# A change to a kernel

A Trainium2 kernel in raw Bass. Each change is traced through the code before it is run; then its result is given, and at the end why.

## The inputs

From the reference program:

~~~python
D_MODEL = 1024
BATCH = 1
SEQ = 512
DEPTH = 1
GRID_W = 64
PLE_DIM = 256
ATT_HEADS = 8
ATT_KV_HEADS = 2
HEAD_DIM = 128
Q_BLOCK = 128
ROPE_THETA = 10000.0
DN_HEADS = 8
DN_DK = 128
DN_DV = 128
CONV_K = 5
CHUNK = 64
EPS = 1e-6
ATT_W = ATT_HEADS * HEAD_DIM
KV_W = ATT_KV_HEADS * HEAD_DIM
DN_KW = DN_HEADS * DN_DK
DN_VW = DN_HEADS * DN_DV
IN_SIZES = (ATT_W, KV_W, KV_W, ATT_W,
            DN_KW, DN_KW, DN_VW, 2 * DN_HEADS, 2 * DN_HEADS, DN_VW,
            D_MODEL, D_MODEL)
IN_W = ATT_W + 2 * KV_W + ATT_W + 2 * DN_KW + DN_VW + 4 * DN_HEADS + DN_VW + 2 * D_MODEL
DEPTH_2 = 2
N_MIXERS = 2
SB_HEADS = 16
SB_HEAD_DIM = D_MODEL // SB_HEADS
DIFF_HEADS = 8
DIFF_HEAD_DIM = D_MODEL // (2 * DIFF_HEADS)
DIFF_V_DIM = 2 * DIFF_HEAD_DIM
ROPE_THETA_2 = 500000.0
ROT_DIM = DIFF_HEAD_DIM // 4
D_FF = -(-8 * D_MODEL // (3 * 256)) * 256
NEG_INF = -1e30
N_SB = (DEPTH_2 + 1) // 2
N_DIFF = DEPTH_2 // 2
_drawn_inputs = setup_inputs
def setup_inputs(seed=0):
    out = dict(first_inputs(seed))
    for name, value in second_inputs(seed + 1).items():
        if name != "x":
            out[name + "_2"] = value
    return out
def setup_inputs(seed=0):
    import zlib
    import numpy as np
    out = dict(_drawn_inputs(seed))
    spreads = {}
    factors = {'q_norm': 8.0,
     'k_norm': 8.0,
     'dn_norm': 3.491,
     'norm_post': 3.733,
     'ple_norm': 4.334,
     'attn_norm_2': 4.256,
     'q_norm_2': 8.0,
     'k_norm_2': 8.0,
     'lambda_q1_2': 4.366,
     'lambda_k1_2': 3.401,
     'lambda_q2_2': 3.251,
     'lambda_k2_2': 8.0,
     'sub_norm_2': 146.119,
     'ffn_norm_2': 4.393}
    for name, (base, spread) in spreads.items():
        noise = np.random.default_rng([zlib.crc32(name.encode()), seed]).standard_normal(out[name].shape)
        drawn = base * np.exp(spread * noise) if base else spread * noise
        out[name] = __import__('jax').numpy.asarray(drawn.astype(out[name].dtype))
    for name, factor in factors.items():
        out[name] = (out[name] * factor).astype(out[name].dtype)
    return out
~~~

## The kernel

This version passes the check below. Parts that the changes do not touch are left out, as marked.

~~~python
import math
from contextlib import ExitStack
import numpy as np
import concourse.bass as bass
from concourse import mybir
F32 = mybir.dt.float32
F32R = mybir.dt.float32r
I32 = mybir.dt.int32
ALU = mybir.AluOpType
ACT = mybir.ActivationFunctionType
AX_X = mybir.AxisListType.X
S = 512
KT = 8
EPS = 1e-6
FFN_TILES = 22
FFN_HALF = 11
LAM_INIT = 0.8 - 0.6 * math.exp(-0.3)
MAGIC = 12582912.0
TWO_PI = 2.0 * math.pi
PI_A = 6.28125
PI_B = 2029.0 / 2 ** 20
# ... lines 22 to 28 stand in the diff
               ("ffn1", 8), ("q_norm", 1), ("k_norm", 1), ("dn_norm", 1), ("sub_norm", 1), ("q2", 1), ("k2", 1),
               ("conv", 120), ("a_log", 16), ("dt_bias", 16), ("lq1", 64), ("lk1", 64), ("lq2", 64), ("lk2", 64),
               ("invf", 1)):
    VECS[_n] = (_at, _w)
    _at += _w
NVEC = _at
class Queue:
    def __init__(self, sem):
        self.sem, self.n, self.items, self.waited = sem, 0, [], {}
    def wait(self, *toks):
        for t in toks:
            if t is None:
                continue
            if isinstance(t, (list, tuple)) and not isinstance(t, Tok):
                self.wait(*t)
                continue
            if self.waited.get(id(t.sem), 0) < t.value:
                self.waited[id(t.sem)] = t.value
                self.items.append(("wait", t.sem, t.value))
    def do(self, fn, *after):
        self.wait(*after)
        self.n += 1
        self.items.append(("inc", fn, self.sem, 1))
        return Tok(self.sem, self.n)
# ... lines 53 to 58 stand in the diff
        self.items.append(("inc", fn, line.sem, 16))
        return Tok(line.sem, line.n)
    def emit(self, eng):
        for it in self.items:
            if it[0] == "wait":
                eng.wait_ge(it[1], it[2])
            elif it[0] == "inc":
                it[1](eng).then_inc(it[2], it[3])
            else:
                it[1](eng)
class Tok:
    def __init__(self, sem, value):
        self.sem, self.value = sem, value
class Line:
    def __init__(self, sem):
        self.sem, self.n = sem, 0
class Slot:
    def __init__(self, ap):
        self.ap, self.free = ap, ()
class Ring:
    def __init__(self, aps):
        self.slots, self.i = [Slot(a) for a in aps], -1
    def ready(self):
        return any(s.free is not None for s in self.slots)
    def next(self):
        for _ in self.slots:
            self.i += 1
            s = self.slots[self.i % len(self.slots)]
            if s.free is not None:
                break
        assert s.free is not None, "taken before it was given back"
        free, s.free = s.free, None
        return s, free
def build(nc, wstream, wba, consts, vecs, cossin, pos, xT, pT, outT):
    ctx = ExitStack()
    with ctx:
        def sb(name, shape, dt=F32):
            return ctx.enter_context(nc.sbuf_tensor(name, shape, dt))
        def sem(name):
            return ctx.enter_context(nc.semaphore(name))
        PE, DV, AC, PO, SP = (Queue(sem(n)) for n in ("pe", "dve", "act", "pool", "sp"))
        NRAW, NSPL = 2, 2
        raw = sb("raw", [128, NRAW, 2048])
        spl = sb("spl", [128, NSPL, 2, 2048], F32R)
        x = sb("x", [128, KT, S])
        hh = sb("hh", [128, KT, S], F32R)
        hl = sb("hl", [128, KT, S], F32R)
        cst = sb("cst", [128, len(CONST_NAMES), 128])
# ... lines 107 to 114 stand in the diff
        psum = [ctx.enter_context(nc.psum_tensor(f"ps{i}", [128, S], F32)) for i in range(8)]
        def A(i, n=None):
            return arena[:, i, :] if n is None else arena[:, i:i + n, :]
        def R(i):
            return arena_r[:, i, :]
        C = {n: cst[:, i, :] for i, n in enumerate(CONST_NAMES)}
        def V(name, j=0, n=1):
            a = VECS[name][0] + j
            return vec[:, a:a + n]
        eps = small[:, 0:1]
        lam_n = small[:, 1:2]
        sm_at = [2]
        def cols(n):
            a = sm_at[0]
            sm_at[0] += n
            assert sm_at[0] <= 640
            return small[:, a:a + n]
        def tt(q, out, a, b, op, *after):
            return q.do(lambda e: e.tensor_tensor(out, a, b, op), *after)
        def ts(q, out, a, s1, s2, op0, op1, *after):
            if s2 is None:
                return q.do(lambda e: e.tensor_scalar(out, a, s1, None, op0), *after)
            return q.do(lambda e: e.tensor_scalar(out, a, s1, s2, op0, op1), *after)
        def stt(out, a, s1, b, op0, op1, *after):
            return DV.do(lambda e: e.scalar_tensor_tensor(out=out, in0=a, scalar=s1, in1=b, op0=op0, op1=op1),
                         *after)
        def act(out, a, func, *after, **kw):
            return AC.do(lambda e: e.activation(out, a, func, **kw), *after)
        def copy(q, out, a, *after):
# ... lines 144 to 150 stand in the diff
            f = lambda e: e.transpose(out, in_, C["ident"])
            return PE.do(f, *after) if inc else PE.raw(f, *after)
        def split(hi, lo, src, *after):
            t = DV.do(lambda e: e.tensor_copy(hi, src), *after)
            return tt(DV, lo, src, hi.bitcast(F32), ALU.subtract, t)
        l_c = Line(sem("l_c"))
        t_c = [SP.dma(lambda e: e.dma_start(cst[:, :, :], consts), l_c),
               SP.dma(lambda e: e.dma_start(vec[:, :], vecs), l_c)]
        l_x = Line(sem("l_x"))
        t_x = SP.dma(lambda e: e.dma_start(x[:, :, :], xT), l_x)
        wb = A(38, 2).rearrange("p a b -> p (a b)")
        wbr = arena_r[:, 38:40, :].rearrange("p a b -> p (a b)")
        wb_raw, wb_hi, wb_lo = wb[:, 0:256], wbr[:, 256:512], wbr[:, 512:768]
        t_wb = SP.dma(lambda e: e.dma_start(wb_raw, wba), l_x)
# ... lines 165 to 170 stand in the diff
            name=nc.get_next_instruction_name(), act_func_set_id=SET_LN_EXP)))
        n_pairs = wstream.shape[0]
        lines = [Line(sem(f"l_w{i}")) for i in range(NRAW)]
        dma_tok, split_tok = {}, {}
        raw_free = [()] * NRAW
        spl_free = [()] * NSPL
        def load_pair(p):
            i = p % NRAW
            dma_tok[p] = SP.dma(lambda e: e.dma_start(raw[:, i, :], wstream[p]), lines[i], raw_free[i])
        def split_pair(p):
            if p >= n_pairs:
# ... lines 182 to 185 left out
            for a in range(2):
                c = slice(a * 1024, a * 1024 + 1024)
                last = split(spl[:, j, 0, c], spl[:, j, 1, c], raw[:, i, c])
# ... lines 189 to 195 left out
        def block():
# ... lines 197 to 201 left out
            c = slice(b * 128, b * 128 + 128)
            return spl[:, j, 0, c], spl[:, j, 1, c], split_tok[p], b == 15, j
        lanes = {}
        def spawn(lane, gen):
            lanes.setdefault(lane, []).append(gen)
        def step():
            for lane in list(lanes):
# ... lines 209 to 214 left out
        def drain(*names):
            n = 0
            while any(lanes.get(k) for k in (names or list(lanes))):
                step()
                n += 1
                assert n < 100000
# ... lines 221 to 227 left out
        def gemm(a, K, done, ks=None):
            slot, free = main.next()
            PE.wait(free)
# ... lines 231 to 244 left out
        def gemm_tok(a, done):
# ... lines 246 to 251 left out
            for tb in range(4):
# ... lines 253 to 255 left out
                PE.wait(free)
# ... lines 257 to 291 left out
        def norm_to(a, gain, acc, tmp, rs, bank, srcs_tok, pre=None, squared=None):
# ... lines 293 to 311 left out
        X = [x[:, k, :] for k in range(KT)]
# ... lines 313 to 324 left out
        def rope_gen(key, slot, tok, dst, wcol, ones_m, n, rot_m, cosv, sinv, tmp_ring, aux_ring, after=()):
            tmp, tfree = tmp_ring.next()
            t_, sq, rs = tmp.ap
            t1 = act(sq, slot.ap, ACT.Square, tok, tfree)
            t2 = act(t_, slot.ap, ACT.Identity, tok, after, scale=wcol)
# ... lines 330 to 332 left out
            t3 = mm(b.ap, ones_m, sq, True, True, t1, free)
            t4, t4r = rstd_from(b.ap, rs, n, t3)
            b.free = (t4r,)
            b2, free = aux_ring.next()
            t5 = mm(b2.ap, rot_m, t_, True, True, t2, free)
            t6 = tt(PO, t_, t_, cosv, ALU.mult, t5, t2, after)
            t7 = tt(DV, sq, b2.ap, sinv, ALU.mult, t5, t3, after)
            b2.free = (t7,)
            t8 = tt(DV, t_, t_, sq, ALU.add, t6, t7)
            t9 = tt(DV, dst, t_, rs, ALU.mult, t8, t4)
# ... lines 343 to 350 left out
        def v_done(tb, slot, tok):
            t = copy(AC if tb % 2 else DV, vtok[:, tb, :], slot.ap[:, 0:256], tok)
# ... lines 353 to 357 left out
        def g3(c):
            return c.rearrange("p (t n) -> p t n", t=4)
        gcol, beta, neg_eg, edec, graw = (cols(64) for _ in range(5))
        gt0, gt1 = cols(64), cols(64)
        eglast = cols(64)
        bankg = Slot(side[3])
        tok = None
        for tb in range(4):
            o = bankg.ap[:, tb * 32:tb * 32 + 32]
            c = slice(tb * 128, tb * 128 + 128)
            for k in range(KT):
                wh, wl = wb_hi[:, k * 32:k * 32 + 32], wb_lo[:, k * 32:k * 32 + 32]
                mm(o, hh[:, k, c], wh, k == 0 and tb == 0, False, h.tok[k], t_wbs, inc=False)
                mm(o, hh[:, k, c], wl, False, False, inc=False)
                tok = mm(o, hl[:, k, c], wh, False, k == 7, inc=k == 7)
# ... lines 373 to 375 left out
        t1 = act(g3(beta), db, ACT.Exp, tok, scale=-1.0)
        t1 = ts(DV, beta, beta, 1.0, None, ALU.add, None, t1)
        t_beta = DV.do(lambda e: e.reciprocal(beta, beta), t1)
        tl = None
        for tb in range(4):
            tl = tt(DV, g3(gt0)[:, tb, :], da[:, tb, :], V("dt_bias", 0, 16), ALU.add, tok, t_const, t1)
        t2 = act(gt1, gt0, ACT.Abs, tl)
        t2 = act(gt1, gt1, ACT.Exp, t2, scale=-1.0)
        t2 = act(gt1, gt1, ACT.Ln, t2, bias=1.0)
        t3 = stt(gt0, gt0, 0.0, gt1, ALU.max, ALU.add, t2)
        alog = cols(16)
        t4 = act(alog, V("a_log", 0, 16), ACT.Exp, t_const)
        for tb in range(4):
            t5 = stt(g3(graw)[:, tb, :], g3(gt0)[:, tb, :], -1.0, alog, ALU.mult, ALU.mult, t3, t4)
        step()
        bankc = Slot(side[4])
        cum = bankc.ap[:, 0:64].rearrange("p (t n) -> p t n", t=4)
        for tb in range(4):
            mm(cum[:, tb, 0:8], C["tri_u"], g3(graw)[:, tb, 0:8], tb == 0, False, t5, inc=False)
            mm(cum[:, tb, 8:16], C["tri_l"], g3(graw)[:, tb, 8:16], False, False, inc=False)
        t6 = mm(bankc.ap[:, 128:192], C["ones"], graw, False, True)
        t_gcol = copy(DV, gcol, bankc.ap[:, 0:64], t6)
        t7 = act(neg_eg, bankc.ap[:, 0:64], ACT.Exp, t6, t_gcol)
        t_neg = ts(DV, neg_eg, neg_eg, -1.0, None, ALU.mult, None, t7)
        t8 = tt(DV, edec, bankc.ap[:, 128:192], gcol, ALU.subtract, t_gcol, t6, t7)
        t_edec = act(edec, edec, ACT.Exp, t8)
        step()
# ... lines 403 to 409 stand in the diff
        ring_s = Ring([side[3], side[4]])
        ring_t = Ring([side[1], side[2]])
        ring_o = Ring([side[0], side[5]])
        ring_s.slots[0].free = (t_gT,)
        ring_s.slots[1].free = (t7, t8)
        ring_o.slots[0].free = nb.free
        p_ring = Ring([X[0], X[1], X[2]])
        for s in p_ring.slots:
            s.free = (t_x_dead,)
        pt_ring = Ring([x[:, 3:7, :], A(32, 4)])
        pt_ring.slots[0].free = (t_x_dead,)
        sil = Ring([A(36), A(37)])
# ... lines 422 to 425 left out
        def gqa_head(hd):
            g = hd // 4
            pt, pfree = pt_ring.next()
            tpt = []
            for qb in range(4):
                s, free = ring_s.next()
                t = mm(s.ap, qT[hd][:, qb * 128:qb * 128 + 128], kT[g], True, True,
                       free, q_tok[f"q{hd}"], q_tok[f"k{g}"])
# ... lines 434 to 436 left out
                tm = DV.do(lambda e, a=s.ap, m=m: e.tensor_reduce(m, a, AX_X, ALU.max, negate=True), t)
                p, free2 = p_ring.next()
                te = act(p.ap, s.ap, ACT.Exp, tm, free2, bias=m, accum_out=su)
                s.free = (te, tm)
                tr1 = DV.do(lambda e, su=su, rr=rr: e.reciprocal(rr, su), te)
                tp = ts(DV, p.ap, p.ap, rr, None, ALU.mult, None, tr1)
                yield
                b, free3 = ring_t.next()
                for kb in range(4):
                    t = tr(b.ap[:, kb * 128:kb * 128 + 128], p.ap[:, kb * 128:kb * 128 + 128], tp, free3,
                           inc=kb == 3)
                p.free = (t,)
                tc = copy(DV if qb % 2 else AC, pt.ap[:, :, qb * 128:qb * 128 + 128],
                          b.ap.rearrange("p (k q) -> p k q", k=4), t, pfree)
                b.free = (tc,)
                tpt.append(tc)
                yield
            o, free = ring_o.next()
            for kb in range(4):
                t = mm(o.ap, vtok[:, kb, g * 128:g * 128 + 128], pt.ap[:, kb, :], kb == 0, kb == 3,
                       tpt, free, v_tok[kb], inc=kb == 3)
            pt.free = (t,)
            while hd not in ua_tok:
                yield
            t = tt(DV, ua[hd], ua[hd], o.ap, ALU.mult, t, ua_tok[hd])
            o.free = (t,)
            att_done[hd] = t
        def att_all():
            for hd in range(8):
                yield from gqa_head(hd)
        def silu_done(dst, toks, i):
            def done(slot, tok):
                b, free = sil.next()
                t = sigmoid_(b.ap, slot.ap, tok, free)
                t = tt(DV, dst, slot.ap, b.ap, ALU.mult, t)
# ... lines 472 to 475 left out
        ring_t.slots[0].free = aux.slots[0].free
        ring_t.slots[1].free = aux.slots[1].free
        pt_ring.slots[1].free = rope_tmp.slots[0].free + rope_tmp.slots[1].free
        sil.slots[0].free = rope_tmp.slots[1].free
        sil.slots[1].free = rope_tmp.slots[1].free
        spawn("att", att_all())
        for i in range(8):
            gemm(h, KT, silu_done(ua[i], ua_tok, i))
        for i in range(8):
            gemm(h, KT, silu_done(ud[i], ud_tok, i))
        drain("att")
# ... lines 487 to 502 stand in the diff
        obank = Slot(side[5])
        for s, t in zip(prep_banks.slots, (ring_o.slots[0].free, ring_t.slots[0].free, ring_t.slots[1].free)):
            s.free = t
        for s, t in zip(scan_banks.slots, (ring_s.slots[0].free, ring_s.slots[1].free)):
            s.free = t
        obank.free = ring_o.slots[1].free
        obank_free = [obank.free]
        conv_in = {}
        prep_done = {}
        dn_tok = {}
        def conv_evict(i):
            def done(slot, tok):
                p, free = pads.next()
                t = copy(AC, p.ap[:, 2:514], slot.ap, tok, free, t_pad)
# ... lines 517 to 521 left out
        def conv_gen(i):
            p, t = conv_in[i]
            while not acc_ring.ready():
                yield
            a, free = acc_ring.next()
            w = lambda j: V("conv", i * 5 + j)
            t = ts(DV, a.ap, p.ap[:, 0:512], w(0), None, ALU.mult, None, t, free)
            for j in range(1, 5):
                t = stt(a.ap, p.ap[:, j:j + 512], w(j), a.ap, ALU.mult, ALU.add, t)
            p.free = (t,)
            t = sigmoid_(e_tile, a.ap, t, e_free[0])
            t = tt(DV, a.ap, a.ap, e_tile, ALU.mult, t)
            e_free[0] = t
            conv_out[i] = (a, t)
            if i < 16:
                while (i % 8) not in keep_of:
                    yield
                kp, kfree = keep_of[i % 8]
                if i < 8:
                    dst, dfree = q_tile, q_free[0]
                else:
                    dst, dfree = kp.ap["k"], kfree
                ta = act(e_tile, a.ap, ACT.Square, t, e_free[0])
                yield
                b, bfree = prep_banks.next()
                tb_ = mm(b.ap, C["ones"], e_tile, True, True, ta, bfree)
                tc, tcr = rstd_from(b.ap, e_tile, 1, tb_)
                b.free = (tcr,)
                td = stt(dst, a.ap, 128.0 ** -0.5 if i < 8 else 1.0, e_tile, ALU.mult, ALU.mult, tc, t, dfree)
                e_free[0] = td
                a.free = (td,)
                qk_tok[i] = td
            else:
                yield
        keep_of, qk_tok = {}, {}
        g4 = lambda ap: ap.rearrange("p (c n) -> p c n", c=4)
        bc4 = lambda m: m.unsqueeze(1).to_broadcast([128, 4, 128])
        def prep_gen(hd):
            while not keep.ready():
                yield
            keep_of[hd] = keep.next()
            kp, kfree = keep_of[hd]
            K = kp.ap
            while hd + 8 not in qk_tok or hd not in qk_tok:
                yield
            tq, tk = qk_tok[hd], qk_tok[hd + 8]
            kt_, qt_ = g4(K["k"]), g4(q_tile)
            bk, f = prep_banks.next()
            for c in range(4):
                t = tr(bk.ap[:, c * 128:c * 128 + 128], kt_[:, c, :], tk, f, inc=c == 3)
            last = []
            for d in range(2):
                for c in range(4):
                    tkd = ts(DV, g4(K[f"kd{d}"])[:, c, :], g4(bk.ap)[:, c, :],
                             g3(edec)[:, c, d * 8 + hd:d * 8 + hd + 1], None, ALU.mult, None, t, gate_tok, kfree)
            bk.free = (tkd,)
            yield
            while hd + 16 not in conv_out:
                yield
            a, ta = conv_out[hd + 16]
            bv, f = prep_banks.next()
            for c in range(4):
                t = tr(bv.ap[:, c * 128:c * 128 + 128], g4(a.ap)[:, c, :], ta, f, inc=c == 3)
            a.free = (t,)
            tv = copy(AC, K["v"], bv.ap, t, kfree)
            bv.free = (tv,)
            yield
            bkk, f = prep_banks.next()
            for c in range(4):
                mm(bkk.ap[:, c * 128:c * 128 + 128], kt_[:, c, :], kt_[:, c, :], c == 0, c == 3, f, inc=False)
            bkq, f = prep_banks.next()
# ... lines 593 to 670 stand in the diff
        st_tok = [None, None]
        rv_free = [(), ()]
        on_free = [()]
        def scan_gen(hd):
            while hd not in prep_done:
                yield
            kp, _ = keep_of[hd]
            K = kp.ap
            pre = prep_done[hd]
            first = True
            tS, tSr = [None, None], [(), ()]
            tvn, trd = [None, None], [rv_free[0], rv_free[1]]
            tU = [None, None]
            for s in range(4):
                cs = (s, 3 - s)
                tr_ = [None, None]
                for d in range(2):
                    c = cs[d]
                    col = d * 8 + hd
                    r = rv[:, d, 0, :]
                    if s == 0:
                        continue
                    b, f = scan_banks.next()
                    t = mm(b.ap[:, 0:128], g4(K["k"])[:, c, :], st[:, d, s % 2, :], True, True, tS[d], f)
                    tr_[d] = stt(r, b.ap[:, 0:128], g3(neg_eg)[:, c, col:col + 1], g4(K["v"])[:, c, :], ALU.mult,
                                 ALU.add, t, tU[d], gate_tok)
                    b.free = (tr_[d],)
                yield
                for d in range(2):
                    c = cs[d]
                    col = d * 8 + hd
                    rhs = g4(K["v"])[:, c, :] if s == 0 else rv[:, d, 0, :]
                    b, f = scan_banks.next()
                    t = mm(b.ap[:, 0:128], g4(K[f"X{d}"])[:, c, :], rhs, True, True, tr_[d], f, pre)
                    tvn[d] = act(rv[:, d, 1, :], b.ap[:, 0:128], ACT.Identity, t, trd[d], tU[d],
                                 scale=g3(beta)[:, c, col:col + 1])
                    b.free = (tvn[d],)
                    tU[d] = t
                if s > 0:
                    for d in range(2):
                        c = cs[d]
                        oc = obank.ap[:, c * 128:c * 128 + 128]
                        mm(oc, st[:, d, s % 2, :], g4(K[f"qe{d}"])[:, c, :], False, False, tS[d], inc=False)
                yield
                for d in range(2):
                    c = cs[d]
                    oc = obank.ap[:, c * 128:c * 128 + 128]
                    to = mm(oc, rv[:, d, 1, :], g4(K[f"AT{d}"])[:, c, :], first, False, tvn[d], obank_free[0])
                    first = False
                    trd[d] = to
                    if s < 3:
                        b, f = scan_banks.next()
                        t = mm(b.ap[:, 0:128], g4(K[f"kd{d}"])[:, c, :], rv[:, d, 1, :], True, True, tvn[d], f)
                        trd[d] = t
                        nxt = st[:, d, (s + 1) % 2, :]
                        if s == 0:
                            tS[d] = copy(DV, nxt, b.ap[:, 0:128], t, st_tok[d])
                        else:
                            e0 = (d * 8 + hd) * 4 + c
                            tS[d] = stt(nxt, st[:, d, s % 2, :], eglast[:, e0:e0 + 1], b.ap[:, 0:128], ALU.mult,
                                        ALU.add, t, tS[d])
                        b.free = (tS[d],)
                yield
            rv_free[0], rv_free[1] = trd
# ... lines 735 to 737 left out
            t1 = act(sq_, obank.ap, ACT.Square, to, on_free[0])
            t2 = act(o_, obank.ap, ACT.Identity, to, on_free[0], scale=V("dn_norm"))
            obank_free[0] = (t1, t2)
            yield
            b, f = scan_banks.next()
            t3 = mm(b.ap, C["ones"], sq_, True, True, t1, f)
            t4, t4r = rstd_from(b.ap, sq_, 128, t3)
            b.free = (t4r,)
            t5 = tt(DV, o_, o_, sq_, ALU.mult, t4, t2)
            t6 = tt(DV, ud[hd], ud[hd], o_, ALU.mult, t5, ud_tok[hd])
            on_free[0] = t6
            dn_tok[hd] = t6
        for hd in range(8):
            spawn("prep", prep_gen(hd))
            spawn("scan", scan_gen(hd))
            for j in (1, 0, 2):
                while not pads.ready():
# ... lines 755 to 761 stand in the diff
        yA, yD = Act_(TR(16, 8), TR(0, 8)), Act_(TR(24, 8), TR(8, 8))
        halves = Ring([R(38), R(39)])
        def split_in_place(a, src, k, *after):
            b, free = halves.next()
            t = DV.do(lambda e: e.tensor_copy(b.ap, src[k]), free, *after)
            t = tt(DV, a.lo[k], src[k], b.ap.bitcast(F32), ALU.subtract, t)
            a.tok[k] = copy(AC, a.hi[k], b.ap.bitcast(F32), t)
            b.free = (a.tok[k],)
        for k in range(KT):
            split_in_place(yA, ua, k, t_all)
        gates = Ring([A(32), A(33), A(34)])
        prod = Ring([A(35), A(36)])
        gate_of = {}
        def gate_done(slot, tok):
            b, free = gates.next()
            gate_of["g"] = (b, sigmoid_(b.ap, slot.ap, tok, free, t_all))
            slot.free = (gate_of["g"][1],)
        mix_a = {}
        def y_att_done(m):
            def done(slot, tok):
                b, t = gate_of["g"]
                mix_a[m] = tt(DV, X[m], slot.ap, b.ap, ALU.mult, tok, t, t_all)
                b.free = slot.free = (mix_a[m],)
            return done
        for m in range(KT):
            gemm(h, KT, gate_done)
            gemm(yA, KT, y_att_done(m))
            split_in_place(yD, ud, m, t_all)
        t_ya = main.slots[main.i % 2].free
        mix = Act_(TR(16, 8), TR(0, 8))
        def y_dn_done(m):
            def done(slot, tok):
                b, t = gate_of["g"]
                p, free = prod.next()
                t = tt(DV, p.ap, slot.ap, b.ap, ALU.mult, tok, t, free, t_all)
                b.free = slot.free = (t,)
                t = tt(DV, X[m], X[m], p.ap, ALU.add, t, mix_a[m])
                p.free = (mix.put(m, X[m], t, t_ya),)
# ... lines 800 to 805 left out
        t_yd = main.slots[main.i % 2].free
        ones_bank = Slot(side[0])
        ones_bank.free = t_all
        t_x = SP.dma(lambda e: e.dma_start(x[:, :, :], xT), l_x, t_mix)
        pin = A(12, 2)
        t_p = SP.dma(lambda e: e.dma_start(pin, pT), l_x, t_yd)
        pa = Act_(TR(8, 2), TR(10, 2))
        y = T(24, 8)
# ... lines 814 to 850 left out
        gates2.slots[0].free = gates2.slots[1].free = (x_tok[KT - 1],)
# ... lines 852 to 885 left out
        def stage_end():
            return (Tok(DV.sem, DV.n), Tok(AC.sem, AC.n), Tok(PO.sem, PO.n), Tok(PE.sem, PE.n))
# ... lines 888 to 943 left out
        l_out = Line(sem("l_out"))
# ... lines 945 to 960 left out
        def stick_head(m, b):
# ... lines 962 to 964 left out
            slot, tq, tk = qk_of[m]
# ... lines 966 to 970 left out
            for kb in (3, 2, 1, 0):
# ... lines 972 to 980 left out
                t1 = stt(sp.ap[:, 0:n], za, 0.0, ea, ALU.max, ALU.add, t, spf)
                e.free = (t1,)
                t1 = tt(PO, sp.ap[:, 0:128], sp.ap[:, 0:128], C["strict_u"], ALU.mult, t1)
                yield
                mm(z.ap[:, 0:128], C["ident"], C["neg_ge"], False, False, t1, inc=False)
                t2 = mm(za, C["neg_tri_l"], sp.ap[:, 0:n], False, kb == 3)
                if kb < 3:
                    t2 = mm(z.ap[:, 128:n], C["neg_ones"], su.ap[:, kb * 128 + 128:S], False, True, tsum)
                    if kb:
                        t3 = tt(PO, su.ap[:, kb * 128 + 128:S], su.ap[:, kb * 128 + 128:S], sp.ap[:, 128:n],
# ... lines 991 to 999 left out
                t4 = mm(o.ap[:, kb * 128:S], v8[:, kb, c], w.ap[:, 0:n], kb == 3, kb == 0, tw,
# ... lines 1001 to 1031 left out
        halves.slots[0].free = halves.slots[1].free = t0
# ... lines 1033 to 1062 left out
        t1 = DV.do(lambda e: e.tensor_tensor_reduce(kk[:, 64:128], V("lq2", 0, 64), V("lk2", 0, 64), 1.0, 0.0,
# ... lines 1064 to 1090 left out
        def diff_head(m):
# ... lines 1092 to 1096 left out
            for qb in range(4):
# ... lines 1098 to 1101 left out
                for j in range(2):
                    b, f = sbk.next()
                    r = slice(64 * j, 64 * j + 64)
                    mm(b.ap[:, 0:n], q_[r, qb * 128:n], k_[r, 0:n], True, False, f, q_tok["q", m], q_tok["k", m],
                       inc=False)
# ... lines 1107 to 1122 left out
                for kb in range(qb + 1):
                    t2 = tr(b.ap[:, kb * 128:kb * 128 + 128], p1[:, kb * 128:kb * 128 + 128], t, f, inc=kb == qb)
# ... lines 1125 to 1132 left out
            for kb in range(4):
                t = mm(o.ap[:, kb * 128:S], v8[:, kb, m * 128:m * 128 + 128], at.ap[:, kb, kb * 128:S], kb == 0,
                       kb == 3, f, [o_tok[m, qb] for qb in range(4)], vt_tok[kb, m // 2], inc=kb == 3)
            at.free = (t,)
            tn, tf = onr.next()
            t1 = act(tn.ap[1], o.ap, ACT.Square, t, tf)
            t2 = act(o8[m], o.ap, ACT.Identity, t, t_subw, scale=subw)
            o.free = (t1, t2)
            yield
            b, f = tbk.next()
            t3 = mm(b.ap, C["ones"], tn.ap[1], True, True, t1, f)
            t4, t4r = rstd_from(b.ap, tn.ap[1], 128, t3)
            b.free = (t4r,)
            t = tt(DV, o8[m], o8[m], tn.ap[1], ALU.mult, t2, t4)
# ... lines 1147 to 1151 left out
        for m in range(8):
# ... lines 1153 to 1156 left out
            for nm, wc, dst in (("q", q2w, slot_.ap[0]), ("k", V("k2"), slot_.ap[1])):
                def done(bk, tok, nm=nm, wc=wc, dst=dst, free_=free_, m=m):
                    spawn("rope", rope_gen((nm, m), bk, tok, dst, wc, C["blk64"], 64, C["rot_b"], cos2, sin2,
# ... lines 1160 to 1166 left out
        halves.slots[0].free = halves.slots[1].free = t0
        for k in range(KT):
            split_in_place(oB, o8, k, o_tok[k], t0)
        sq_bufs = (A(24), [A(25), A(26)], A(27))
        out_proj(oB)
        ffn(1)
        SP.wait(Tok(l_out.sem, l_out.n))
        block_ = ctx.enter_context(nc.Block())
        block_.sync(SP.emit)
        block_.tensor(PE.emit)
        block_.vector(DV.emit)
        block_.scalar(AC.emit)
        block_.gpsimd(PO.emit)
def shape_constants():
    i = np.arange(128)
    one = lambda m: m.astype(np.float32)
    r, c = i[:, None], i[None, :]
    m = {"ident": one(r == c), "ones": np.ones((128, 128), np.float32), "blk64": one(r // 64 == c // 64),
         "rot_a": one((c == r + 1) & (r % 2 == 0)) - one((r == c + 1) & (c % 2 == 0)),
         "rot_b": one((c == r + 8) & (r % 64 < 8)) - one((r == c + 8) & (c % 64 < 8)),
# ... lines 1187 to 1196 stand in the diff
    ang = np.concatenate([(t // 64).astype(np.float32)[:, None] * inv, (t % 64).astype(np.float32)[:, None] * inv], 1)
    cs = np.stack([np.repeat(np.cos(ang), 2, axis=1).T, np.repeat(np.sin(ang), 2, axis=1).T], axis=1)
    inv2 = np.zeros((128, 1), np.float32)
    f2 = (np.float32(500000.0) ** (-np.arange(0, 16, 2, dtype=np.float32) / np.float32(16))).astype(np.float32)
    for b in (0, 8, 64, 72):
        inv2[b:b + 8, 0] = f2
    return np.ascontiguousarray(cst), np.ascontiguousarray(cs.astype(np.float32)), inv2
def lay_out(a):
    out = []
    blocks = []
    def fm(w, c0, n=1, k0=0, k1=None):
        k1 = w.shape[0] // 128 if k1 is None else k1
        for m in range(n):
            for k in range(k0, k1):
                blocks.append(w[k * 128:k * 128 + 128, c0 + m * 128:c0 + m * 128 + 128])
                if len(blocks) == 16:
                    out.append(np.concatenate(blocks, axis=1))
                    blocks.clear()
    def tm(w, c0, n):
        assert not blocks
        for j in range(n):
            out.append(w[:, c0 + j * 256:c0 + j * 256 + 256].reshape(8, 128, 256).transpose(1, 0, 2).reshape(128, 2048))
# ... lines 1219 to 1224 left out
    for hd in range(8):
        for j in (1, 0, 2):
            fm(w, 2560 + 1024 * j + 128 * hd)
# ... lines 1228 to 1236 left out
    for i in range(2):
# ... lines 1238 to 1243 left out
        for half in range(2):
            for k in range(FFN_HALF * half, FFN_HALF * half + FFN_HALF):
# ... lines 1246 to 1251 left out
def vectors(a, inv2):
# ... lines 1253 to 1256 left out
    col = lambda w: w.reshape(8, 128).T
# ... lines 1258 to 1297 left out
~~~

## The check

Each version is built for the chip and then run in the instruction-level simulator with its race detector on. The run must end, and the outputs must be finite and agree with the reference within bounds. A version can fail by a data race, a semaphore race, a deadlock, NaN or inf, wrong values, a read of memory that it has not written, or a refusal by the build. The simulator fills memory that was never written with NaN and refuses most reads of bytes that still belong to an earlier tile. The race detector takes semaphore waits and drains, with what follows from them, as order. Queue order serves between TensorE's matmuls and transposes, except in the row-tile case below; on another engine it does not order a compute instruction's write after an earlier compute instruction's read, whatever the distance. It also counts as data races, when nothing orders them, two engines on one PSUM bank and 32-partition quadrant, reads included; two matmuls from different row tiles of one tiling mode into one bank and quadrant; and two Pool instructions in which different Q7 cores both read or both write the same 16 partitions, the cores being counted from each operand's start partition. A wait on an engine's compute instruction covers its earlier compute instructions. Most reads of SBUF or PSUM bytes last written under another tensor's name are refused, padding included.

## Change 1, to the kernel above

~~~diff
--- before.py
+++ after.py
@@ -22,7 +22,7 @@
 PI_C = TWO_PI - PI_A - PI_B
 SET_LN_EXP = 6
 CONST_NAMES = ["ident", "ones", "blk64", "rot_a", "rot_b", "tri_u", "tri_l", "neg_tri_l", "neg_ones",
-               "strict_u", "neg_ge", "neg64"] + [f"lf{s}" for s in range(7)] + [f"lb{s}" for s in range(7)]
+               "strict_u", "neg_ge", "neg64", "lev01", "lev23", "lev4i"]
 VECS = {}
 _at = 0
 for _n, _w in (("norm_pre", 8), ("norm_post", 8), ("ple_norm", 8), ("attn0", 8), ("attn1", 8), ("ffn0", 8),
@@ -53,6 +53,12 @@
     def raw(self, fn, *after):
         self.wait(*after)
         self.items.append(("raw", fn))
+    def mark_last(self):
+        kind, fn = self.items[-1]
+        assert kind == "raw"
+        self.n += 1
+        self.items[-1] = ("inc", fn, self.sem, 1)
+        return Tok(self.sem, self.n)
     def dma(self, fn, line, *after):
         self.wait(*after)
         line.n += 16
@@ -107,8 +113,10 @@
         vec = sb("vec", [128, NVEC])
         pad = sb("pad", [128, 2, 520])
         small = sb("small", [128, 640])
-        gT = sb("gT", [16, S])
-        NA = 40
+        gTh = sb("gTh", [16, S], F32R)
+        gTl = sb("gTl", [16, S], F32R)
+        ident_r = sb("ident_r", [128, 128], F32R)
+        NA = 41
         with nc.sbuf_tensor("arena", [128, NA, S], F32) as arena:
             pass
         arena_r = sb("arena_r", [128, NA, S], F32R)
@@ -144,7 +152,7 @@
             if q is AC:
                 return AC.do(lambda e: e.activation(out, a, ACT.Copy), *after)
             return q.do(lambda e: e.tensor_copy(out, a), *after)
-        def mm(out, lhsT, rhs, start, stop, *after, inc=True):
+        def mm(out, lhsT, rhs, start, stop, *after, inc=True, tile=False):
             f = lambda e: e.matmul(out, lhsT, rhs, start=start, stop=stop, skip_group_check=True)
             return PE.do(f, *after) if inc else PE.raw(f, *after)
         def tr(out, in_, *after, inc=True):
@@ -165,6 +173,7 @@
         t_cs = SP.dma(lambda e: e.dma_start(A(12, 2), cossin), l_x)
         t_const = t_c[-1]
         t_load = t_cs
+        t_idr = copy(DV, ident_r[:, :], C["ident"], t_const)
         t_pad = DV.do(lambda e: e.memset(pad[:, :, :], 0.0))
         t_eps = DV.do(lambda e: e.memset(eps, EPS))
         AC.raw(lambda e: e.add_instruction(mybir.InstLoadActFuncSet(
@@ -403,7 +412,7 @@
         bankt = Slot(side[3])
         for tb in range(4):
             t9 = tr(bankt.ap[0:16, tb * 128:tb * 128 + 128], g3(gcol)[:, tb, :], t_gcol, t1, tl, inc=tb == 3)
-        t_gT = copy(DV, gT[:, :], bankt.ap[0:16, :], t9)
+        t_gT = split(gTh[:, :], gTl[:, :], bankt.ap[0:16, :], t9)
         gate_tok = (t_gcol, t_beta, t_neg, t_edec, t_gT)
         for i in range(8):
             gemm(h, KT, proj_rope(f"q{i}", qT[i], qw))
@@ -487,16 +496,26 @@
         t_att_last = [att_done[i] for i in range(8)]
         dead = (t_att_last, [s.free for s in p_ring.slots], [s.free for s in pt_ring.slots],
                 [s.free for s in sil.slots])
-        free_tiles = [A(i) for i in range(16)] + [A(i) for i in range(32, 40)] + X
+        free_tiles = [A(i) for i in range(16)] + [A(i) for i in range(32, 41)] + X
         it = iter(free_tiles)
         keep = Ring([{k: next(it) for k in ("k", "v", "X0", "X1", "AT0", "AT1", "qe0", "qe1", "kd0", "kd1")}
                      for _ in range(2)])
-        lev = [{k: next(it) for k in ("B", "C", "M", "T")} for _ in range(2)]
+        LD, LG, LTA = next(it), next(it), next(it)
+        LM = LG
+        LB = [next(it), next(it)]
+        n32 = lambda ap: ap.rearrange("p (g n) -> p g n", n=32)
+        n64 = lambda ap: ap.rearrange("p (g n) -> p g n", n=64)
+        hB, hM, hC0, hC1, hT, hX = (n32(t[:, a:a + 256]) for t in (next(it), next(it), next(it)) for a in (0, 256))
+        TA, M64 = n64(LTA), n64(LM)
+        t_zero = PO.do(lambda e: e.memset(LTA, 0.0), dead)
+        for s in keep.slots:
+            for k in ("X0", "X1"):
+                t_zero = PO.do(lambda e, a=s.ap[k]: e.memset(a, 0.0), dead)
         acc_ring = Ring([next(it), next(it)])
         e_tile, q_tile = next(it), next(it)
         for s in keep.slots + acc_ring.slots:
             s.free = dead
-        e_free, q_free, lev_free = [dead], [dead], [dead, dead]
+        e_free, q_free, lev_free = [dead], [dead], [(dead, t_zero)]
         pads = Ring([pad[:, i, :] for i in range(2)])
         prep_banks = Ring([side[0], side[1], side[2]])
         scan_banks = Ring([side[3], side[4]])
@@ -593,78 +612,150 @@
             for c in range(4):
                 tkq = mm(bkq.ap[:, c * 128:c * 128 + 128], kt_[:, c, :], qt_[:, c, :], c == 0, c == 3, tq, f,
                          inc=c == 3)
+            lf = lev_free[0]
             tX = [None, None]
+            tB = [None, None]
             for d in range(2):
-                L, lf = lev[d], lev_free[d]
                 col = d * 8 + hd
                 bg_, f = prep_banks.next()
-                tg = mm(bg_.ap, C["ident"][0:16, col:col + 1].to_broadcast([16, 128]), gT[:, :], True, True, f,
-                        gate_tok)
-                t1 = act(L["M"], bg_.ap, ACT.Exp, tg, lf)
+                one_col = ident_r[0:16, col:col + 1].to_broadcast([16, 128])
+                mm(bg_.ap, one_col, gTh[:, :], True, False, f, gate_tok, t_idr, inc=False)
+                tg = mm(bg_.ap, one_col, gTl[:, :], False, True)
+                t1 = act(LG, bg_.ap, ACT.Exp, tg, lf, tX[0])
                 for c in range(4):
-                    t2 = ts(DV, g4(L["C"])[:, c, :], g4(bg_.ap)[:, c, :], g3(gcol)[:, c, col:col + 1], 0.0,
-                            ALU.subtract, ALU.min, tg, t1, lf)
+                    t2 = ts(DV, g4(LD)[:, c, :], g4(bg_.ap)[:, c, :], g3(gcol)[:, c, col:col + 1], 0.0,
+                            ALU.subtract, ALU.min, tg, t1, lf, tX[0])
                 bg_.free = (t1, t2)
                 edge = 127 if d == 0 else 0
                 e0 = (d * 8 + hd) * 4
-                t3 = copy(PO, eglast[:, e0:e0 + 4], g4(L["M"])[:, :, edge], t1)
-                t4 = tt(PO, K[f"qe{d}"], q_tile, L["M"], ALU.mult, t1, tq, kfree)
-                t5 = act(L["C"], L["C"], ACT.Exp, t2)
-                t6 = tt(PO, g4(L["C"]), g4(L["C"]), bc4(C["tri_u" if d == 0 else "tri_l"]), ALU.mult, t5)
-                t7 = tt(DV, K[f"AT{d}"], bkq.ap, L["C"], ALU.mult, t6, tkq, kfree)
+                t3 = copy(PO, eglast[:, e0:e0 + 4], g4(LG)[:, :, edge], t1)
+                t4 = tt(PO, K[f"qe{d}"], q_tile, LG, ALU.mult, t1, tq, kfree)
+                t5 = act(LD, LD, ACT.Exp, t2)
+                t6 = tt(PO, g4(LD), g4(LD), bc4(C["tri_u" if d == 0 else "tri_l"]), ALU.mult, t5)
+                t7 = tt(DV, K[f"AT{d}"], bkq.ap, LD, ALU.mult, t6, tkq, kfree)
                 for c in range(4):
-                    t8 = stt(g4(L["B"])[:, c, :], g4(bkk.ap)[:, c, :], g3(beta)[:, c, col:col + 1],
-                             g4(L["C"])[:, c, :], ALU.mult, ALU.mult, t6, tkq, lf)
+                    t8 = stt(g4(LB[d])[:, c, :], g4(bkk.ap)[:, c, :], g3(beta)[:, c, col:col + 1],
+                             g4(LD)[:, c, :], ALU.mult, ALU.mult, t6, tkq, lf)
                 tX[d] = (t3, t4, t7, t8)
+                for b in range(4):
+                    r = slice(32 * b, 32 * b + 32)
+                    tB[d] = copy(DV, hB[r, 4 * d:4 * d + 4, :], g4(LB[d])[r, :, r], t8, lf)
                 yield
             q_free[0] = (tX[0], tX[1])
             bkk.free = bkq.free = (tX[0], tX[1])
-            Tt, Xt = [None, None], [None, None]
-            for s in range(7):
-                tM, tC = [None, None], [None, None]
-                for d in range(2):
-                    L = lev[d]
-                    m = C[("lf" if d == 0 else "lb") + str(s)]
-                    tC[d] = tt(PO, g4(L["C"]), g4(L["B"]), bc4(m), ALU.mult, tX[d], Tt[d], Xt[d])
-                yield
-                for d in range(2):
-                    L = lev[d]
-                    b, f = prep_banks.next()
+            def level_mask(s):
+                src = C[("lev01", "lev23", "lev4i")[s // 2]][:, 64 * (s % 2):64 * (s % 2) + 64]
+                return src.rearrange("p (d n) -> p d n", d=2).unsqueeze(2).to_broadcast([128, 2, 4, 32])
+            d4 = lambda ap: ap.rearrange("p (d c) n -> p d c n", d=2)
+            hC = (hC0, hC1)
+            tCs = [tt(PO, d4(hC[s]), d4(hB), level_mask(s), ALU.mult, tB, lf) for s in range(2)]
+            idc = C["lev4i"][:, 64:96].unsqueeze(1).to_broadcast([128, 8, 32])
+            tXc = tt(DV, hX, idc, hC0, ALU.subtract, tCs[0], lf)
+            tTc = DV.do(lambda e: e.transpose(hT.rearrange("p g n -> p (g n)"), hX.rearrange("p g n -> p (g n)")),
+                        tXc, lf)
+            for s in range(1, 5):
+                yield
+                b, f = prep_banks.next()
+                bb = n32(b.ap[:, 0:256])
+                first = True
+                for g in range(8):
+                    for q in range(4):
+                        r = slice(32 * q, 32 * q + 32)
+                        t = mm(bb[r, g, :], hC[s % 2][r, g, :], hT[r, g, :], True, True, f, tCs[s % 2], tTc,
+                               inc=g == 7 and q == 3)
+                if s < 4:
+                    n = (s + 1) % 2
+                    tCs[n] = tt(PO, d4(hC[n]), d4(hB), level_mask(s + 1), ALU.mult, t if s > 1 else None, tXc)
+                tM = copy(AC, hM, bb, t, lf)
+                b.free = (tM,)
+                yield
+                b, f = prep_banks.next()
+                bb = n32(b.ap[:, 0:256])
+                for g in range(8):
+                    for q in range(4):
+                        r = slice(32 * q, 32 * q + 32)
+                        t = mm(bb[r, g, :], hM[r, g, :], hX[r, g, :], True, True, f, tM, tXc, inc=g == 7 and q == 3)
+                tXc = tt(DV, hX, hX, bb, ALU.subtract, t)
+                b.free = (tXc,)
+                tTc = DV.do(lambda e: e.transpose(hT.rearrange("p g n -> p (g n)"),
+                                                  hX.rearrange("p g n -> p (g n)")), tXc)
+            tE = []
+            for d in range(2):
+                for q in range(4):
+                    r = slice(32 * q, 32 * q + 32)
+                    tE.append(copy(AC, g4(K[f"X{d}"])[r, :, r], hX[r, 4 * d:4 * d + 4, :], tXc, kfree, lf))
+                a = 2 * d
+                for q in range(a, a + 2):
+                    r = slice(32 * q, 32 * q + 32)
+                    tE.append(copy(DV, TA[r, 4 * d:4 * d + 4, 32 * (q - a):32 * (q - a) + 32],
+                                   hT[r, 4 * d:4 * d + 4, :], tTc, lf))
+            yield
+            b, f = prep_banks.next()
+            bb = n32(b.ap[:, 0:256])
+            sd = lambda d, u: (2 * u + d, 2 * u + 1 - d)
+            for d in range(2):
+                for u in range(2):
+                    sr, ds = (slice(32 * q, 32 * q + 32) for q in sd(d, u))
                     for c in range(4):
-                        rhs = C["ident"] if s == 0 else g4(L["T"])[:, c, :]
-                        t = mm(b.ap[:, c * 128:c * 128 + 128], g4(L["C"])[:, c, :], rhs, c == 0, c == 3,
-                               tC[d], Tt[d], f, inc=c == 3)
-                    if s == 0:
-                        Tt[d] = tt(DV, g4(L["T"]), bc4(C["ident"]), g4(b.ap), ALU.subtract, t, tX[d])
-                        Xt[d] = tt(DV, g4(K[f"X{d}"]), bc4(C["ident"]), g4(L["C"]), ALU.subtract, tC[d], kfree, t)
-                        b.free = (Tt[d],)
-                    else:
-                        tM[d] = copy(AC, L["M"], b.ap, t, Tt[d], Xt[d])
-                        b.free = (tM[d],)
-                yield
-                if s == 0:
-                    continue
-                for d in range(2):
-                    L, XX = lev[d], K[f"X{d}"]
-                    if s < 6:
-                        b, f = prep_banks.next()
-                        for c in range(4):
-                            t = mm(b.ap[:, c * 128:c * 128 + 128], g4(XX)[:, c, :], g4(L["M"])[:, c, :], c == 0,
-                                   c == 3, tM[d], Xt[d], f, inc=c == 3)
-                        Tn = tt(DV, L["T"], L["T"], b.ap, ALU.subtract, t)
-                        b.free = (Tn,)
-                    b, f = prep_banks.next()
+                        t = mm(bb[ds, 4 * d + c, :], g4(LB[d])[sr, c, ds], hT[sr, 4 * d + c, :], True, True, f, tTc,
+                               tX[d], inc=c == 3 and u == 1, tile=True)
+                q = AC if d == 0 else DV
+                for u in range(2):
+                    ds = slice(32 * sd(d, u)[1], 32 * sd(d, u)[1] + 32)
+                    tM = copy(q, hM[ds, 4 * d:4 * d + 4, :], bb[ds, 4 * d:4 * d + 4, :], t)
+                if d == 0:
+                    tM0 = tM
+            b.free = (tM0, tM)
+            yield
+            b, f = prep_banks.next()
+            bb = n32(b.ap[:, 0:256])
+            for d in range(2):
+                for u in range(2):
+                    sr, ds = (slice(32 * q, 32 * q + 32) for q in sd(d, u))
                     for c in range(4):
-                        t = mm(b.ap[:, c * 128:c * 128 + 128], g4(L["M"])[:, c, :], g4(XX)[:, c, :], c == 0,
-                               c == 3, tM[d], Xt[d], f, inc=c == 3)
-                    Xt[d] = tt(DV, XX, XX, b.ap, ALU.subtract, t)
-                    b.free = (Xt[d],)
-                    if s < 6:
-                        Tt[d] = Tn
-                    yield
+                        g = 4 * d + c
+                        mm(bb[sr, g, :], hM[ds, g, :], hX[ds, g, :], True, True, f, tM0, tM, inc=False, tile=True)
+                        if u == d:
+                            mm(bb[ds, g, :], hX[ds, g, :], hM[ds, g, :], True, True, inc=False, tile=True)
+            t = PE.mark_last()
+            tN = []
             for d in range(2):
-                lev_free[d] = (Xt[d], Tt[d], tX[d])
-            prep_done[hd] = (Xt, tX, tv, tkd, tk)
+                for u in range(2):
+                    sr, ds = (slice(32 * q, 32 * q + 32) for q in sd(d, u))
+                    tN.append(ts(DV, g4(K[f"X{d}"])[sr, :, ds], bb[sr, 4 * d:4 * d + 4, :], -1.0, None, ALU.mult,
+                                 None, t, tE))
+                    if u == d:
+                        lc = slice(32 * d, 32 * d + 32)
+                        tN.append(ts(DV, TA[ds, 4 * d:4 * d + 4, lc], bb[ds, 4 * d:4 * d + 4, :], -1.0, None,
+                                     ALU.mult, None, t, tE))
+            b.free = tuple(tN)
+            yield
+            b, f = prep_banks.next()
+            bb = n64(b.ap)
+            half = (slice(0, 64), slice(64, 128))
+            for d in range(2):
+                sr, ds = half[d], half[1 - d]
+                for c in range(4):
+                    t = mm(bb[ds, 4 * d + c, :], g4(LB[d])[sr, c, ds], TA[sr, 4 * d + c, :], True, True, f, tN, tE,
+                           inc=c == 3, tile=True)
+                tM = copy(AC if d == 0 else DV, M64[ds, 4 * d:4 * d + 4, :], bb[ds, 4 * d:4 * d + 4, :], t, lf)
+                if d == 0:
+                    tM0 = tM
+            b.free = (tM0, tM)
+            yield
+            b, f = prep_banks.next()
+            bb = n64(b.ap)
+            for d in range(2):
+                sr, ds = half[d], half[1 - d]
+                for c in range(4):
+                    g = 4 * d + c
+                    t = mm(bb[sr, g, :], M64[ds, g, :], g4(K[f"X{d}"])[ds, c, ds], True, True, f, tM0, tM,
+                           inc=c == 3, tile=True)
+                tN.append(ts(DV, g4(K[f"X{d}"])[sr, :, ds], bb[sr, 4 * d:4 * d + 4, :], -1.0, None, ALU.mult, None,
+                             t))
+            b.free = (tN[-1], tN[-2])
+            lev_free[0] = (tN[-1], tN[-2], tX[0], tX[1], tTc)
+            prep_done[hd] = (tN, tX, tv, tkd, tk, tE)
         st = sb("st", [128, 2, 2, 128])
         rv = sb("rv", [128, 2, 2, 128])
         on_t = sb("on_t", [128, 2, S])
@@ -755,7 +846,7 @@
                     step()
                 gemm(h, KT, conv_evict(8 * j + hd))
         drain()
-        t_all = [list(dn_tok.values()), prep_done[7][0], prep_done[7][1], rv_free, on_free,
+        t_all = [list(dn_tok.values()), prep_done[7][0], prep_done[7][1], rv_free, on_free, prep_done[7][5],
                  keep.slots[0].free, keep.slots[1].free]
         T = lambda a, n: [A(a + i) for i in range(n)]
         TR = lambda a, n: [R(a + i) for i in range(n)]
@@ -1187,10 +1278,14 @@
          "tri_u": one(r <= c), "tri_l": one(r >= c), "neg_tri_l": -one(r >= c),
          "neg_ones": -np.ones((128, 128), np.float32), "strict_u": one(r < c), "neg_ge": -1e30 * one(r >= c),
          "neg64": -1e30 * one((r < 64) & (c < 64))}
-    for s in range(7):
+    lev = []
+    for s in range(5):
         w = 1 << s
-        f = one((r // (2 * w) == c // (2 * w)) & (r % (2 * w) < w) & (c % (2 * w) >= w))
-        m[f"lf{s}"], m[f"lb{s}"] = f, f.T
+        f = one((r // (2 * w) == c // (2 * w)) & (r % (2 * w) < w) & (c % (2 * w) >= w))[:32, :32]
+        lev.append(np.tile(np.concatenate([f, f.T], axis=1), (4, 1)))
+    lev.append(np.tile(np.concatenate([np.eye(32), np.zeros((32, 32))], axis=1).astype(np.float32), (4, 1)))
+    for n, j in (("lev01", 0), ("lev23", 2), ("lev4i", 4)):
+        m[n] = np.concatenate([lev[j], lev[j + 1]], axis=1)
     cst = np.stack([m[n].astype(np.float32) for n in CONST_NAMES], axis=1)
     t = np.arange(S)
     inv = (np.float32(10000.0) ** (-np.arange(32, dtype=np.float32) / np.float32(32))).astype(np.float32)
~~~

### Trace

1. The hunks in order.
- Constants: the fourteen masks `lf*`/`lb*` become `lev01`, `lev23`, `lev4i`.
- `Queue.mark_last` turns the last raw item into an incrementing one.
- `gT` becomes `gTh`/`gTl` (F32R), `ident_r` is added, and `NA` goes from 40 to 41.
- `mm` gains `tile`, and `ident_r` is copied by DV.
- `t_gT` becomes a `split`.
- The `lev` tiles become LD, LG (= LM), LTA, LB[0..1] and six half tiles. Pool memsets zero LTA and the X tiles, and `lev_free` has one entry.
- `prep_gen`: the 128-wide inversion becomes 32-wide levels, then 32 to 64, then 64 to 128, on `prep_banks`.
- `t_all` gains `prep_done[7][5]`.
- The host masks are rebuilt.

2. Space and tiles. `CONST_NAMES` goes from 26 to 15 entries, 11 × 512 = 5632 bytes saved per partition. Added are 2048 (arena), 2048 (second gT) and 512 (ident_r) = 4608 bytes. `free_tiles` holds 16 + 9 + 8 = 33. Use is 20 (keep) + 3 + 2 + 3 + 2 + 2 = 32. Both fit.

3. Who writes the new names before the first read? `ident_r` is written by DV after `t_const`, and its reader waits `t_idr`. `gTh` and `gTl` come from `split`; the reader waits `gate_tok`, which holds the later token. Both matmul operands are F32R. The pair start=True, then stop=True into one bank accumulates hi plus lo, and `tg` is the second one. Closed.

4. Zeroed tiles. The X off-diagonal blocks and the unused quarters of TA must be zero. Five Pool memsets run after `dead`; `t_zero` is the last token and covers the earlier ones. `lev_free[0] = (dead, t_zero)` reaches AC through `act(LG, ..., lf, tX[0])` and DV through the `ts` on LD. For head 1 the waits were already made on those queues, so the second keep slot is covered. Later heads write the same blocks, so the zeros stay. Closed.

5. Reuse of LD and LG by d=1. `t1` and `t2` wait `tX[0]` = (t3, t4, t7, t8), which holds the Pool reads of LG and the DV reads of LD. LM aliases LG: can M64 be written while Pool still reads LG for d=1? The `tCs` Pool operations come after t3 and t4 of d=1, a wait on them covers the earlier ones, and `tXc` waits `tCs[0]`. The M64 writers wait a PE token that follows. Closed.

6. Levels s=1..4. hC: at s=1, `tCs[0]` rewrites hC0, last read by DV in the first `tXc`, and that token is waited. At s=2, hC1 is rewritten after `t` of s=2, which covers the s=1 matmuls that read it. At s=3, hC0 is rewritten after `t` of s=3. hX: the transpose reads it and the next `tXc` writes it, also on DV, where queue order does not serve. The write waits the second matmul's `t`, and the first matmul waited `tTc`, so the read is ordered. The DVE transpose works in 32×32 blocks (the Trainium skill's VectorE page), exactly what the 32-wide groups need.

7. PSUM in those levels: `bb[r, g, :]` with lhsT and rhs at the same `r = 32q..32q+31`. Row tile q writes quadrant q only. g=0, q=0: row 0 to quadrant 0; g=7, q=3: row 96 to quadrant 3. No quadrant sees two row tiles. AC or DV reads after the last increment. Closed.

8. First bank of the 32 to 64 step. `sd(d,u) = (2u+d, 2u+1-d)` gives (0,0): sr 0, ds 1; (0,1): 2, 3; (1,0): 1, 0; (1,1): 3, 2. The write goes to `bb[ds]` from row tile sr: quadrant 1 from row 0, 3 from row 2, 0 from row 1, 2 from row 3. Each quadrant has one row tile. While PE writes d=1 into quadrants 0 and 2, AC reads quadrants 1 and 3. Different quadrants, so no conflict.

9. Second bank of that step: `mm(bb[sr, g, :], hM[ds...], hX[ds...])`, and when `u == d` also `mm(bb[ds, g, :], hX[ds...], hM[ds...])`. The row tile is ds in both. By hand:
- d=0, u=0 (sr 0, ds 1): row tile 1 into quadrant 0, and row tile 1 into quadrant 1, g = 0..3.
- d=0, u=1 (sr 2, ds 3): row tile 3 into quadrant 2, g = 0..3.
- d=1, u=0 (sr 1, ds 0): row tile 0 into quadrant 1, g = 4..7.
- d=1, u=1 (sr 3, ds 2): row tile 2 into quadrant 3 and into quadrant 2, g = 4..7.
Quadrant 1 therefore receives row tiles 1 and 0, and quadrant 2 receives row tiles 3 and 2, in one bank.

10. Does anything stand between them? Every first matmul passes `f, tM0, tM`; after the first trip these are already in `waited`, so no wait is emitted, and none of them names a matmul of this batch anyway. All are `inc=False` until `PE.mark_last()`. The `tile` argument is not used in the body of `mm`, so it orders nothing. Columns differ (g 0..3 against 4..7), but the Trainium skill's PSUM page says two TensorE writes from different row tiles into one bank × quadrant raise the collision error, and the collision goes by bank × quadrant, not by address. All operands are 32 rows by 32 columns, one tiling mode. Queue order does not serve across row tiles.

11. `mark_last`: the last item is the raw matmul of d=1, u=1, c=3, a raw kind with no wait behind it, so the assertion holds and n rises by one.

12. 64 to 128 step: with half tiles, d=0 reads rows 0..63 and writes quadrants 2 and 3, and d=1 the reverse. In the second bank d=0 goes from rows 64..127 to quadrants 0 and 1, and d=1 the reverse. One row tile per quadrant; AC in the first bank and DV in the second evicts d=0 while PE writes the other half. Closed.

13. Ring use: bkk and bkq are held while bg_ takes the third bank and gives it back before the yield; later banks are freed before each yield. No assertion and no cycle of waits. `lev_free[0]` includes `tTc` and both last `tN`; `t_all` takes `tE`.

14. Weighing: build, space, waits and values hold in what is printed. The batch of step 9 runs for every head with nothing between the row tiles, so the detector should meet it at head 0 on any schedule. The forecast is a data race, through a PSUM bank and quadrant shared by different row tiles.

Verdict before the run: it fails with a data race (chance of passing: 5 in 100).

### Result

The version failed with a data race.

~~~text
PsumBankConflict: PSUM bank conflict (core 0): PE WRITE(ps3) and the earlier PE WRITE(ps3) both use PSUM bank 3, partitions 32-63, and nothing orders them: the earlier instruction is PE instruction #1488 and engine PE is only synchronized with PE instructions through #1480. PSUM collision: two Tensor Engine matmuls from different row tiles (stationary operands at SBUF partitions 32 and 0, tiling mode 32x32) write the same PSUM bank quadrant (partitions 32-63 and 32-63) without ordering. The PE array runs different row tiles of one tiling mode concurrently; on trn2 this is NRT error 1004 (PSUM_COLLISION) at 4 or more fp32 columns per matmul and silently wrong sums at 1-2 columns.
Prior Instruction I-2026 :  PE Matmult out=[dt.float32@ps3_set+16480:[[512, 32], [1, 32]]] in=[dt.float32@x_set+131424:[[4096, 32], [1, 32]], dt.float32@x_set+132448:[[4096, 32], [1, 32]]] start_tensor_calc=True stop_tensor_calc=True tile_size=(32, 32) tile_position=(32, 32) 
Current Instruction I-2031 :  PE Matmult out=[dt.float32@ps3_set+16512:[[512, 32], [1, 32]]] in=[dt.float32@x_set+1408:[[4096, 32], [1, 32]], dt.float32@x_set+384:[[4096, 32], [1, 32]]] start_tensor_calc=True stop_tensor_calc=True tile_size=(32, 32) tile_position=(0, 32) 
Prior Instruction Traceback:
  File
~~~

## Trying a fix

Step 9: I-2026 (16480 = 32 × 512 + 96, d=0, u=0, g=3, row tile 32) and I-2031 (16512, d=1, u=0, g=4, row tile 0) share quadrant 1 of `ps3`. Quadrant 2 mixes 96 and 64 likewise. The transposed products need their own bank; the traceback is cut.

~~~diff
--- before.py
+++ after.py
@@ -709,5 +709,7 @@
             yield
             b, f = prep_banks.next()
+            b2, f2 = prep_banks.next()
             bb = n32(b.ap[:, 0:256])
+            bt = n32(b2.ap[:, 0:256])
             for d in range(2):
                 for u in range(2):
@@ -715,7 +717,8 @@
                     for c in range(4):
                         g = 4 * d + c
-                        mm(bb[sr, g, :], hM[ds, g, :], hX[ds, g, :], True, True, f, tM0, tM, inc=False, tile=True)
+                        mm(bb[sr, g, :], hM[ds, g, :], hX[ds, g, :], True, True, f, f2, tM0, tM, inc=False,
+                           tile=True)
                         if u == d:
-                            mm(bb[ds, g, :], hX[ds, g, :], hM[ds, g, :], True, True, inc=False, tile=True)
+                            mm(bt[ds, g, :], hX[ds, g, :], hM[ds, g, :], True, True, inc=False, tile=True)
             t = PE.mark_last()
             tN = []
@@ -727,7 +730,7 @@
                     if u == d:
                         lc = slice(32 * d, 32 * d + 32)
-                        tN.append(ts(DV, TA[ds, 4 * d:4 * d + 4, lc], bb[ds, 4 * d:4 * d + 4, :], -1.0, None,
+                        tN.append(ts(DV, TA[ds, 4 * d:4 * d + 4, lc], bt[ds, 4 * d:4 * d + 4, :], -1.0, None,
                                      ALU.mult, None, t, tE))
-            b.free = tuple(tN)
+            b.free = b2.free = tuple(tN)
             yield
             b, f = prep_banks.next()
~~~

The main products now give quadrants 0 to 3 the row tiles 32, 0, 96 and 64; the transposed ones give quadrants 1 and 2 the tiles 32 and 64 in the other bank. `bkk` and `bkq` are back, so two of three `prep_banks` are free, and both return before the yield. `mark_last` still meets a raw matmul. The other small steps use one row tile per quadrant. The remaining risk is a later fault that the run never reached. Chance of passing: 85 in 100.

The patched version passed the check.

The run confirms that with the transposed products in a bank of their own nothing collides; the patched version was not run on a chip. The patch cures the fault, for quadrants 1 and 2 alike, and keeps the whole batch under one `mark_last`. It gives up a second `prep_banks` slot for the batch, whose first matmul now also waits `f2`. The printed code shows no other place to mend.

## Why change 1 failed

The deciding rule is the Trainium skill's PSUM rule: two row tiles of one tiling mode must not write one bank and quadrant unordered. Before the change the inversion's matmuls read all 128 partitions, so each bank had a single row tile and queue order served. A chip would be harmed: 32 fp32 columns per matmul lie in the range measured to give error 1004 (this kernel was not run on one).

The trace in hindsight. Step 9 decided it, by listing row tile and quadrant for each d and u; step 10 closed off any ordering by waits, queue or separate columns. Both hold. Recounted: 26 to 15 constants save 5632 bytes against 4608 added; 33 free tiles against 32 taken; five memsets; the hC rewrites at s = 1, 2, 3. The patched version keeps the space, the zeroed tiles, the level loop and the 64-wide step, so the simulator bears out what steps 2 to 8 and 12 conclude. It says nothing of a chip. Step 13's ring account also carries over: at least two banks are free where the patched version takes two, and both are given back before the yield.

To carry over. When a change lets matmuls that use only part of the rows of the array share a PSUM bank, list for each quadrant the row tile, taken from the operands' start partition, of every write. Two writes to one bank and quadrant from different row tiles of one tiling mode can collide, even in separate columns, unless a wait that covers the earlier matmul, or an explicit drain, orders them.
